# A change to a kernel

A Trainium2 kernel in raw Bass. Each change is traced through the code before it is run; then its result is given, and at the end why.

## The inputs

From the reference program:

~~~python
D_MODEL = 1024
BATCH = 1
SEQ = 512
DEPTH = 2
CTX_LEN = 256
GRID_W = 64
N_EVEN = (DEPTH + 1) // 2
N_ODD = DEPTH // 2
N_ADA = 9
D_FF = 2816
HY_WIDTH = 512
RG_WIDTH = 512
EV_IN = 3 * HY_WIDTH + 2 * RG_WIDTH
EV_MIX = HY_WIDTH + RG_WIDTH
HY_SHORT = 3
HY_EMB = 33
HY_BANDS = (HY_EMB - 1) // 2
HY_FILT_HIDDEN = 64
HY_TARGET = 1e-2
HY_DECAY_PCT_SHORT = 0.3
HY_DECAY_PCT_LONG = 1.5
HY_MAX_DECAY = math.log(HY_TARGET) / HY_DECAY_PCT_SHORT
HY_MIN_DECAY = math.log(HY_TARGET) / HY_DECAY_PCT_LONG
HY_SHIFT = 0.05
RG_CONV = 4
RG_PAD_L = 2
RG_PAD_R = 1
RG_BLOCKS = 8
RG_BLOCK_DIM = RG_WIDTH // RG_BLOCKS
RG_C = 8.0
MLA_HEADS = 16
MLA_Q_LORA = 768
MLA_KV_LORA = 256
MLA_NOPE = 64
MLA_ROPE = 32
MLA_V = 64
MLA_IN = MLA_Q_LORA + MLA_KV_LORA + MLA_ROPE
MLA_SCALE = (MLA_NOPE + MLA_ROPE) ** -0.5
ROPE_AXIS_PAIRS = MLA_ROPE // 4
ROPE_BASE = 10000.0
Q_BLOCK = 128
ALPHA = (2.0 * DEPTH) ** 0.25
BETA = (8.0 * DEPTH) ** -0.25
LN_EPS = 1e-6
RMS_EPS = 1e-6
~~~

The reference program's inputs, by name, type and shape:

~~~text
x: float32 [1, 512, 1024]
c: float32 [1, 1024]
ctx: float32 [1, 256, 1024]
c_ctx: float32 [1024]
ada_w: float32 [2, 1024, 9216]
ada_b: float32 [2, 9216]
ln_g: float32 [2, 3, 1024]
ln_b: float32 [2, 3, 1024]
ffn_w_in: float32 [2, 2, 1024, 5632]
ffn_w_out: float32 [2, 2, 2816, 1024]
ev_w_in: float32 [1, 1024, 2560]
ev_w_out: float32 [1, 1024, 1024]
hy_conv_w: float32 [1, 3, 1536]
hy_conv_b: float32 [1, 1536]
hy_filt_w1: float32 [1, 33, 64]
hy_filt_b1: float32 [1, 64]
hy_filt_w2: float32 [1, 64, 64]
hy_filt_b2: float32 [1, 64]
hy_filt_w3: float32 [1, 64, 1024]
hy_sin_freq: float32 [1, 2, 64]
hy_bias: float32 [1, 512]
rg_conv_w: float32 [1, 4, 512]
rg_conv_b: float32 [1, 512]
rg_a_w: float32 [1, 2, 8, 64, 64]
rg_a_b: float32 [1, 2, 512]
rg_x_w: float32 [1, 2, 8, 64, 64]
rg_x_b: float32 [1, 2, 512]
rg_lambda: float32 [1, 2, 512]
mla_w_in: float32 [1, 1024, 1056]
mla_q_norm: float32 [1, 768]
mla_kv_norm: float32 [1, 256]
mla_w_q_up: float32 [1, 768, 1536]
mla_w_kv_up: float32 [1, 256, 2048]
mla_w_out: float32 [1, 1024, 1024]
~~~

## The kernel

This version passes the check below. Parts that the changes do not touch are left out, as marked.

~~~python
import math
from contextlib import ExitStack
import numpy as np
import concourse.bass as bass
from concourse import mybir
P = 128
D = 1024
KC = D // P
LAT, CTX = 512, 256
TOK = LAT + CTX
# ... lines 11 to 17 stand in the diff
DEPTH = 2
N_ADA = 9
NM = DEPTH * N_ADA * KC
# ... lines 21 to 27 left out
HC = HY // P
# ... lines 29 to 52 left out
VEC = {}
# ... lines 54 to 91 left out
VT = -(-VROWS // P)
# ... lines 93 to 102 left out
def build(nc, A, out):
    stack = ExitStack()
    def sem(name):
        return nc.alloc_semaphore(name)
    BASE = 16512
    free = [BASE]
    def sb(name, shape, dt=F32, at=None):
        size = 4 * int(np.prod(shape[1:]))
        if at is None:
            at = free[0]
            free[0] += -(-size // 32) * 32
        assert at + size <= 229344, (name, at + size - 229344)
        return nc.alloc_sbuf_tensor_at(name, list(shape), dt, offset=at)
    X = sb("X", [P, KC, TOK])
# ... lines 117 to 122 left out
    WHI = {s: sb(f"WHI{s}", [P, 2048], F32R) for s in "AB"}
    WLO = {s: sb(f"WLO{s}", [P, 2048], F32R) for s in "AB"}
    r1 = free[0]
    WHI["W"] = sb("WHIW", [P, 2048], F32R)
    WLO["W"] = sb("WLOW", [P, 2048], F32R)
# ... lines 128 to 134 stand in the diff
    VECS = sb("VECS", [P, VT * P])
    MOD = sb("MOD", [P, NM, 2])
    NCOEF = DEPTH * 3
    CG = sb("CG", [P, NCOEF + 1, KC, 2])
    CB = sb("CB", [P, NCOEF + 1, KC, 2])
    AG = sb("AG", [P, NCOEF + 1, KC])
    AB = sb("AB", [P, NCOEF + 1, KC])
    GATE = sb("GATE", [P, DEPTH * 3, KC, 2])
    ID = sb("ID", [P, P])
    ONES = sb("ONES", [P, P])
    EPS = sb("EPS", [P, 1])
# ... lines 146 to 151 left out
    ADA = [sb(f"ADA{s}", [P, D]) for s in range(ADA_RING)]
# ... lines 153 to 269 left out
    OUT = sb("OUT", [P, LAT // P, D], F32, at=h_at)
    KF = nc.dram_tensor("filter_spectra", (LB + CB_, P, 2, HY), F32, kind="Internal").ap()
    PSALL = nc.alloc_psum_tensor("PSALL", [P, 8, 512], F32)
    PS = [PSALL[:, b, :] for b in range(8)]
# ... lines 274 to 283 left out
    silu = {s: sem(f"silu_{s}") for s in "AB"}
    mul = {s: sem(f"mul_{s}") for s in "AB"}
# ... lines 286 to 293 stand in the diff
    pad_zero, conv, mx_taken = sem("pad_zero"), sem("conv"), sem("mx_taken")
    ut_pe, ut_ok = sem("ut_pe"), sem("ut_ok")
# ... lines 296 to 298 left out
    r_in, r_sq, r_m, r_b, r_scan, r_y, y_rg = (sem(f"r_{n}") for n in ("in", "sq", "m", "b", "scan", "y", "y_rg"))
# ... lines 300 to 306 left out
        sem(n) for n in ("rot_in", "v_in", "v_hi", "v_lo", "v_pe", "v_th", "v_tl", "kr", "krp"))
# ... lines 308 to 310 left out
        sem(n) for n in ("q_pe", "k_pe", "q_rot", "q_hi", "q_lo", "k_ev", "k_hi", "k_lo"))
    s_pe, s_max, s_nb, s_exp, s_inv, s_norm, t_pe, pt_hi, pt_lo, av_pe, o_tmp, o_add = (
        sem(n) for n in ("s_pe", "s_max", "s_nb", "s_exp", "s_inv", "s_norm", "t_pe", "pt_hi", "pt_lo", "av_pe", "o_tmp", "o_add"))
# ... lines 314 to 324 left out
    plan = {}
    def stage(name, **steps):
        plan[name] = Counts(**count)
        for k, v in steps.items():
            count[k] += v
    def ffn_plan(name, S, ada=0):
        stage(name, ada=ada, q=6 * FI, A=S * FI, B=S * FI, W=KC * S * FI, evac=KC * S * FI, g=FI, gB=FI - 1 + S, gs=S * FI)
    def ln_plan(name, S):
        stage(name, ln=S, h=KC * S)
# ... lines 334 to 379 left out
    MLA_UNITS = {2: ("W", 0, 2, 0), 3: ("A", 3, 5, 3), 4: ("B", 2, 4, 0)}
    def KR_PARTS(raw, t):
        src = raw[:, 0:KC * ROPE].rearrange("p (k n) -> p k n", k=KC)
        dst = t[:, 0:KC * 2 * ROPE].rearrange("p (k n) -> p k n", k=KC)
        halves = lambda x: x.rearrange("p k (a f j) -> p k a f j", a=2, f=2)
# ... lines 385 to 429 left out
    HALVED = ('ln4', 'final')
    LN_PARTS = {"h0": 2, "ln0": 2, "ln1": 2, "ln2": 2, "ln3": 2, "ln4": 1, "final": 1}
    def parts_of(name):
        return 2 if name in HALVED else LN_PARTS[name]
    def part(name, a):
        if name in HALVED:
            return CTX * a, CTX, 0
        s = ORDER[LN_PARTS[name]][a]
        return *SEGS[s], s
    def h_slot(name, a, m):
        h = plan[name].h
        if name in HALVED:
            return H32[:, m % 4 // 2, CTX * (m % 2):CTX * (m % 2) + CTX], (h + KC * a + m - 3 if KC * a + m >= 4 else h)
        if LN_PARTS[name] == 2 and a == 0:
# ... lines 444 to 456 stand in the diff
        lo, n, _ = part(name, a)
        return SQ4[m][:, :] if name == "ln4" and a == 0 else SQ[:, m, lo:lo + n]
    block = stack.enter_context(nc.Block())
    @block.sync
    def _(sp):
        rows = {}
        for name, src in (("ada_b", A["ada_b"].rearrange("l (r n) -> (l r) n", n=P)),
                          ("c", A["c"].rearrange("a (r n) -> (a r) n", n=P)),
                          ("c_ctx", A["c_ctx"].rearrange("(r n) -> r n", n=P)),
                          ("ln_g", A["ln_g"].rearrange("l j (r n) -> (l j r) n", n=P)),
                          ("ln_b", A["ln_b"].rearrange("l j (r n) -> (l j r) n", n=P)),
                          ("hy_conv_w", A["hy_conv_w"].rearrange("l j (r n) -> (l j r) n", n=P)),
# ... lines 469 to 480 left out
        for n, src in enumerate((A["hy_filt_b1"][0], A["hy_filt_b2"][0], A["hy_sin_freq"][0, 0], A["hy_sin_freq"][0, 1])):
            sp.dma_start(FVEC[:, n:n + 1], src.rearrange("(p a) -> p a", a=1)).then_inc(flt_in, 16)
        for dst, src in ((FEATS, A["feats"]), (FW1, A["hy_filt_w1"][0]), (FW2, A["hy_filt_w2"][0]), (FW3, A["hy_filt_w3"][0])):
# ... lines 484 to 493 left out
        def ffn_load(w_in, w_out, slot, u, half, q, i=0):
# ... lines 495 to 553 left out
        sp.wait_ge(lo_done, plan["ev_out"].q)
# ... lines 555 to 558 left out
        sp.wait_ge(pe["A"], plan["ev_out"].A)
        sp.wait_ge(pe["B"], plan["ev_out"].B)
# ... lines 561 to 593 left out
        for n, at in enumerate(MLA_COLS):
# ... lines 595 to 599 left out
            if n == 1:
                sp.wait_ge(evac, plan["ln2"].evac)
# ... lines 602 to 627 left out
        for e, (t, half) in enumerate(FIN_TILES):
# ... lines 629 to 633 left out
    def _(pool):
        pool.memset(ID[:, :], 0.0).then_inc(const_ok, 1)
        pool.memset(ONES[:, :], 1.0).then_inc(const_ok, 1)
        pool.memset(EPS[:, :], LN_EPS).then_inc(const_ok, 1)
# ... lines 638 to 654 left out
        def add_chunks(name, S, a, evicted):
            lo, n, _ = part(name, a)
# ... lines 657 to 789 left out
    def _(act):
# ... lines 791 to 827 left out
        def h_make(j, name, a, m):
            lo, n, s = part(name, a)
            h32, free = h_slot(name, a, m)
            if free:
                act.wait_ge(h_lo, free)
            act.activation(h32, X[:, m, lo:lo + n], ACT.Identity, bias=CB[:, j, m, s:s + 1],
                           scale=CG[:, j, m, s:s + 1]).then_inc(ln_h32, 1)
            act.wait_ge(ln_h32, plan[name].h + KC * a + m + 1)
            act.activation(HHI[:, m, lo:lo + n], h32, ACT.Copy).then_inc(h_hi, 1)
        def split_hi(slot, half, q, i, wait_pe):
# ... lines 838 to 840 left out
            act.activation(WHI[slot][:, 1024 * half:1024 * half + 1024], RAW[raw_slot(q)][:, :],
                           ACT.Copy).then_inc(hi_done, 1)
# ... lines 843 to 888 left out
        def wide(name, ada, nxt):
# ... lines 890 to 900 left out
            def gate_hi(slot, i):
                act.wait_ge(mul[slot], p.gs + 2 * (i + 1))
                act.wait_ge(pe["W"], p.W + 2 * KC * i)
                act.activation(GHI[slot][:, :], GM[slot][:, :], ACT.Copy).then_inc(ghi[slot], 1)
            def first_copy(slot, i):
                v = seven(name, slot, i)
                act.wait_ge(mul["BA"["AB".index(slot)]], p.gs + 2 * (i if slot == "A" else i + 1))
                act.wait_ge(g_pe, 5 * v + 1)
                act.activation(P1[:, :], PS[0 if slot == "A" else 3][:, 0:HALF], ACT.Copy).then_inc(g_p1, 1)
# ... lines 910 to 917 left out
            def raw_hi(n, q, i, taken):
                act.wait_ge(raw_in[raw_slot(q)], raw_value(q, i))
                act.wait_ge(*taken)
                act.activation(WSH[:, 0:2, :], RAW[raw_slot(q)][:, :].rearrange("p (a n) -> p a n", a=2),
                               ACT.Copy).then_inc(g_hi, 1)
# ... lines 923 to 926 left out
            def second_hi(n, q, i, taken):
                act.wait_ge(raw_in[raw_slot(q + 1)], raw_value(q + 1, i))
                act.wait_ge(*taken)
                act.activation(WSH[:, 6, :], RAW[raw_slot(q + 1)][:, 512:1024], ACT.Copy).then_inc(g_hi, 1)
# ... lines 931 to 953 left out
            def t_high(dst, src, count):
                act.wait_ge(t_mix, 28 * blk + count)
                act.activation(dst, src, ACT.Copy).then_inc(t_hi, 1)
# ... lines 957 to 1010 left out
        def next_unit(name, slot):
            p, n = plan[name], "AB".index(slot)
            if name == "mla_in" and slot == "B":
                act.wait_ge(raw_in[raw_slot(p.q + 2)], raw_value(p.q + 2))
                act.wait_ge(pe["B"], p.B)
                for src, dst in KR_PARTS(RAW[raw_slot(p.q + 2)], WHI["B"]):
                    x = act.activation(dst, src, ACT.Copy)
# ... lines 1018 to 1020 left out
            for half in range(2):
                split_hi(slot, half, p.q + 2 * n + half, 0, used if used else None)
# ... lines 1023 to 1039 stand in the diff
                act.activation(ROOT1[:, 0:1], EPS[:, 0:1], ACT.Sqrt)
                mean(0)
# ... lines 1042 to 1050 stand in the diff
            def h(a, m):
                act.wait_ge(ln_n, KC * (p.ln + a) + m + 1)
                h_make(j, name, a, m)
            if name == "ln4":
                next_unit(nxt, "A")
            mean(0)
            for m in range(KC):
                square(0, m)
            if name == "ln1":
# ... lines 1060 to 1062 left out
            root(0)
            if name == "ln4":
                act.wait_ge(pe["W"], plan["ffn3"].W)
            if parts_of(name) == 2:
                for m in range(KC):
                    if m == 5 and name != "ln1":
# ... lines 1069 to 1079 left out
        def even_mixer():
# ... lines 1081 to 1087 left out
            def decays(n):
# ... lines 1089 to 1097 left out
                for s in range(2):
                    lo, w = GSEGS[s]
                    act.wait_ge(gate_pe, 2 * n + s + 1)
                    for v, (dst, bias) in enumerate(((RR, ab), (IG[n % 3], xb))):
                        act.activation(dst[:, lo:lo + w], gate_bank(s, v), ACT.Sigmoid,
                                       bias=VECS[:, bias + col:bias + col + 1]).then_inc(r_sig, 1)
# ... lines 1104 to 1106 left out
                act.activation(AA[n % 2][:, :], RR[:, :], ACT.Exp, scale=SPL[:, 6, col:col + 1]).then_inc(r_exp, 1)
                act.activation(TH[n % 2][:, :], RR[:, :], ACT.Tanh, scale=SPL[:, 7, col:col + 1]).then_inc(r_tanh, 1)
            def root(n):
                act.wait_ge(r_m, n + 1)
                act.activation(TH[n % 2][:, :], TH[n % 2][:, :], ACT.Sqrt).then_inc(r_sqrt, 1)
            pad = 0
            for u in range(10):
# ... lines 1114 to 1126 left out
                if u == 9:
                    for t in range(TB):
                        act.wait_ge(ut_pe, t + 1)
                        act.activation(ut_tile(t), PS[t % 3][:, :], ACT.Copy).then_inc(ut_ok, 1)
                for s in range(2):
                    for half in range(2):
# ... lines 1133 to 1137 left out
                        else:
# ... lines 1139 to 1141 left out
                            act.activation(PAD[k % 3][:, LAG + lo:LAG + lo + n], src, ACT.Copy).then_inc(mx_taken, 1)
# ... lines 1143 to 1181 left out
        def odd_mixer():
            p = plan["mla_in"]
            def in_split(u):
                slot, free, _, _ = MLA_UNITS[u]
# ... lines 1186 to 1191 left out
            def root(e, rs, lo, n, width, last):
                act.wait_ge(mr_pe, last)
                act.activation(rs[:, lo:lo + n], PS[6 + e % 2][:, 0:n], ACT.Sqrt, bias=EPS[:, 0:1], scale=1.0 / width)\
                    .then_inc(mr_std, 1)
            qn = VEC["mla_q_norm"][0]
            def queries_in(u):
                slot, _, done, b = MLA_UNITS[u]
                act.wait_ge(pe[slot], {"A": p.A, "B": p.B, "W": p.W}[slot] + done)
                for half in range(2):
                    c = 2 * (u - 2) + half
                    act.activation(QNH[:, c, :], PS[b + half][:, :], ACT.Identity, bias=ZERO[:, 0:1],
                                   scale=VECS[:, qn + c:qn + c + 1]).then_inc(qc_hi, 1)
                    square(2 * KVC + 2 * (u - 2) + half, PS[b + half][:, :], LAT)
            def values(t):
                act.wait_ge(v_pe, t + 1)
                act.activation(VALL[:, 4 * (t % 2):4 * (t % 2) + 4, :, t // 2, 0, :],
                               PS[V_BANKS[t % 4]][:, :].rearrange("p (i z n) -> p i z n", i=4, z=2), ACT.Copy).then_inc(v_th, 1)
            in_split(2)
            act.wait_ge(pe["A"], p.A + 3)
            for s in range(2):
                lo, n = SEGS[s]
                for half in range(2):
                    src = PS[half][:, 0:LAT] if s == 0 else PS[2][:, CTX * half:CTX * half + CTX]
                    act.activation(KV[:, half, lo:lo + n], src, ACT.Copy).then_inc(m_taken, 1)
# ... lines 1216 to 1221 left out
            act.activation(KRT[NOPE:QD, LAT:TOK], PS[5][0:ROPE, 0:CTX], ACT.Copy).then_inc(m_taken, 1)
# ... lines 1223 to 1228 left out
            for to in (0, ROPE, QD):
                act.activation(KRT[to:to + ROPE, :], KRT[NOPE:QD, :], ACT.Copy).then_inc(krp, 1)
            for e, (T, chunks, lo, n, rs, width) in enumerate(RMS):
                for c in range(chunks):
                    act.wait_ge(mr_n, e * KVC + c + 1)
                    act.activation(KVH[:, c, lo:lo + n], T[:, c, lo:lo + n], ACT.Copy).then_inc(mr_hi, 1)
            queries_in(3)
            act.wait_ge(v_in, 16 * KVC)
            act.activation(WVH[:, :, :], VRAW[:, :, :], ACT.Copy).then_inc(v_hi, 1)
            queries_in(4)
            act.wait_ge(krp, 5)
            act.activation(KH[0][NOPE:P, :], KRT[NOPE:P, :], ACT.Copy).then_inc(krp, 1)
# ... lines 1241 to 1340 left out
        def result(a, m):
            row = VEC["ln_b"][0] + KC * (DEPTH * 3 - 1) + m
            tok = slice(CTX * a, CTX * a + CTX)
            act.wait_ge(ln_n, KC * (plan["final"].ln + a) + m + 1)
            act.activation(X[:, m, tok], X[:, m, tok], ACT.Identity, bias=VECS[:, row:row + 1], scale=1.0).then_inc(fin_x, 1)
        def result_out(e):
            t, half = FIN_TILES[e]
            act.wait_ge(fin_tr, e + 1)
            act.activation(OUT[:, t, 512 * half:512 * half + 512], PS[FIN_BANKS[e]][:, :], ACT.Copy).then_inc(fin_cp, 1)
# ... lines 1350 to 1359 left out
    def _(dve):
        dve.memset(AG[:, 0, :], ALPHA).then_inc(coef_ok, 1)
        dve.memset(AB[:, 0, :], 0.0).then_inc(coef_ok, 1)
        for t in range(VT):
            dve.wait_ge(tr_done, t + 1)
            dve.tensor_copy(VECS[:, t * P:(t + 1) * P], PS[t % 2][:, 0:P]).then_inc(tr_taken, 1)
# ... lines 1366 to 1453 left out
        def coefs(j, shift, ln=None):
# ... lines 1455 to 1478 left out
        def low(name, a, m):
            lo, n, _ = part(name, a)
# ... lines 1481 to 1483 left out
        def residual(name, S, j):
            for a in range(parts_of(name)):
                lo, n, _ = part(name, a)
                for m in range(KC):
                    dve.wait_ge(ln_h32, plan[name].h + KC * a + m + 1)
                    dve.tensor_scalar(X[:, m, lo:lo + n], X[:, m, lo:lo + n], AG[:, j, m:m + 1],
                                      AB[:, j, m:m + 1], ALU.mult, ALU.add).then_inc(ln_x, 1)
# ... lines 1491 to 1507 stand in the diff
                norm(name, 2, 0, m)
            early = 0 if name == "ln1" else 2
# ... lines 1510 to 1521 left out
        def ln_end(name, S):
            a = parts_of(name) - 1
            inverse(name, S, a)
# ... lines 1525 to 1534 left out
        def ffn(name, S, j, ada, t0, then, nxt, tables=None):
# ... lines 1536 to 1553 left out
            def accumulate(i, e):
# ... lines 1555 to 1559 left out
                dve.scalar_tensor_tensor(X[:, m, lo:lo + n], down_bank(m, s, S), GATE[:, j, m, s:s + 1],
                                         X[:, m, lo:lo + n], ALU.mult, ALU.add).then_inc(evac, 1)
            dve.wait_ge(ln_x, p.h)
# ... lines 1563 to 1580 left out
            def last_chunk(s, m):
                lo, n = SEGS[s]
                dve.wait_ge(pe["W"], p.W + KC * S * (FI - 1) + (KC if s == 0 else 0) + m + 1)
                dve.scalar_tensor_tensor(X[:, m, lo:lo + n], last_bank(s, m), GATE[:, j, m, s:s + 1],
                                         X[:, m, lo:lo + n], ALU.mult, ALU.add).then_inc(evac, 1)
            def half_chunk(a, m):
                lo, n, _ = part(then, a)
# ... lines 1588 to 1590 left out
                dve.scalar_tensor_tensor(X[:, m, lo:lo + n], half_bank(a, m), GATE[:, j, m, 0:1],
                                         X[:, m, lo:lo + n], ALU.mult, ALU.add).then_inc(evac, 1)
# ... lines 1593 to 1603 left out
            if S == 1:
# ... lines 1605 to 1608 left out
                for m in range(3):
                    half_chunk(1, m)
                for m in range(KC):
# ... lines 1612 to 1617 stand in the diff
            for e, s in enumerate(ORDER[2]):
                lo, n = SEGS[s]
                dve.wait_ge(silu["B"], p.gs + S * (FI - 1) + e + 1)
# ... lines 1621 to 1632 left out
            for m in range(4):
                center(then, 2, 0, m)
# ... lines 1635 to 1641 left out
        def wide(name, j, ada, t0, then, nxt, tables=None):
# ... lines 1643 to 1662 left out
            def accumulate(i, e):
# ... lines 1664 to 1666 left out
                dve.scalar_tensor_tensor(X[:, m, lo:lo + n], down_bank(m, s, 2), GATE[:, j, m, s:s + 1],
                                         X[:, m, lo:lo + n], ALU.mult, ALU.add).then_inc(evac, 1)
# ... lines 1669 to 1673 left out
                dve.tensor_tensor(GM[slot][:, HALF:TOK], PS[1 if slot == "A" else 4][:, 0:HALF], P1[:, :],
                                  ALU.add).then_inc(g_add, 1)
            def gate_first(slot, i):
                dve.wait_ge(g_pe, 5 * seven(name, slot, i) + 3)
                dve.tensor_tensor(GM[slot][:, 0:HALF], PS[2 if slot == "A" else 5][:, 0:HALF], P1[:, :],
                                  ALU.add).then_inc(g_add, 1)
            def third_sum(slot, i):
                v = seven(name, slot, i)
                dve.wait_ge(mul["BA"["AB".index(slot)]], p.gs + 2 * (i if slot == "A" else i + 1))
                dve.wait_ge(g_pe, 5 * v + 4)
                dve.wait_ge(g_add, 7 * v + 1)
                dve.tensor_tensor(U3[:, :], PS[0 if slot == "A" else 3][:, 0:HALF], GM[slot][:, HALF:TOK],
                                  ALU.add).then_inc(g_add, 1)
# ... lines 1687 to 1690 left out
                dve.tensor_tensor(GM[slot][:, HALF:TOK], PS[1 if slot == "A" else 4][:, 0:HALF], GM[slot][:, HALF:TOK],
                                  ALU.add).then_inc(g_add, 1)
            def up_second(slot, i):
                v = seven(name, slot, i)
                dve.tensor_tensor(P1[:, :], PS[1 if slot == "A" else 4][:, 0:HALF], U3[:, :], ALU.add).then_inc(g_add, 1)
# ... lines 1696 to 1699 left out
                dve.tensor_tensor(U3[:, :], PS[2 if slot == "A" else 5][:, 0:HALF], U3[:, :], ALU.add).then_inc(g_add, 1)
# ... lines 1701 to 1706 left out
                dve.tensor_tensor(GM[slot][:, HALF:TOK], PS[0 if slot == "A" else 3][:, 0:HALF], GM[slot][:, HALF:TOK],
                                  ALU.add).then_inc(g_add, 1)
# ... lines 1709 to 1791 left out
            def blocks_mixed(k):
# ... lines 1793 to 1798 left out
                done = mixed(dve.tensor_tensor(two, hi[:, y, right], lo[:, y, right], ALU.add), 6 * k + 3)
                dve.wait_ge(t_mix, done)
                done = mixed(dve.tensor_tensor(one, three, one, ALU.subtract), 6 * k + 4)
                dve.wait_ge(t_mix, done)
                done = mixed(dve.tensor_tensor(three, two, three, ALU.subtract), 6 * k + 5)
# ... lines 1804 to 1811 left out
            def fourth(k):
                x, y = slice(2 * k, 2 * k + 2), slice(4 + 2 * k, 6 + 2 * k)
                t, at = HL32[:, x, HALF:TOK], 12 + 4 * k
                done = mixed(dve.tensor_tensor(t, HHI[:, y, 0:HALF].bitcast(F32), HLO[:, y, 0:HALF].bitcast(F32), ALU.add), at + 1)
                dve.wait_ge(t_mix, done)
                done = mixed(dve.tensor_tensor(t, t, TH_[2][k][:, :, :].bitcast(F32), ALU.subtract), at + 2)
                dve.wait_ge(t_mix, done)
                done = mixed(dve.tensor_tensor(t, t, TL_[2][k][:, :, :].bitcast(F32), ALU.subtract), at + 3)
# ... lines 1820 to 1823 left out
            def rebuild_mix(k):
# ... lines 1825 to 1827 left out
                done = mixed(dve.tensor_tensor(t, HHI[:, x, 0:HALF].bitcast(F32), HLO[:, x, 0:HALF].bitcast(F32), ALU.add),
                             20 + 4 * k + 1)
                dve.wait_ge(t_mix, done)
                done = mixed(dve.tensor_tensor(t, t, TH_[1][k][:, :, :].bitcast(F32), ALU.add), 20 + 4 * k + 2)
# ... lines 1832 to 1969 left out
        def even_mixer():
# ... lines 1971 to 1980 left out
            def convolve(k, dst):
                kind, c = CONVS[k]
                taps, at, n, bias = ((4, VEC["rg_conv_w"][0], HC, VEC["rg_conv_b"][0]) if kind == "rg" else
# ... lines 1984 to 2145 left out
        def odd_out():
            b = plan["mla_out"]
            def chunk(m, a=None):
                u, half = m // 2, m % 2
                slot, free = MLA_OUT[u]
                lo, n = SEGS[0] if a is None else (CTX * a, CTX)
                src = PS[MLA_OUT_BANK[m, a]]
                dve.wait_ge(pe[slot], {"A": b.A, "B": b.B, "W": b.W}[slot] + free + 2 * (a or 0) + half + 1)
                dve.scalar_tensor_tensor(X[:, m, lo:lo + n], src[:, 0:n], GATE[:, 4, m, 0:1], X[:, m, lo:lo + n],
                                         ALU.mult, ALU.add).then_inc(evac, 1)
# ... lines 2156 to 2187 left out
        def odd_mixer():
# ... lines 2189 to 2203 left out
            def rms_scale(e, rs, lo, n):
                dve.wait_ge(mr_std, e + 1)
                dve.reciprocal(rs[:, lo:lo + n], rs[:, lo:lo + n]).then_inc(mr_rs, 1)
# ... lines 2207 to 2265 left out
            for i in range(PAIRS):
                more = i + 1 < PAIRS
                for s in range(8):
# ... lines 2269 to 2273 left out
                    dve.tensor_reduce(st[:, 0:1], SC_(g), mybir.AxisListType.X, ALU.max).then_inc(s_max, 1)
# ... lines 2275 to 2279 left out
                    dve.reciprocal(st[:, 3:4], st[:, 2:3]).then_inc(s_inv, 1)
# ... lines 2281 to 2290 left out
            odd_out()
        odd_mixer()
        ln_end("ln4", 1)
# ... lines 2294 to 2304 stand in the diff
            dve.wait_ge(fin_tr, e + 1)
            dve.tensor_copy(OUT[:, t, 512 * half:512 * half + 512], PS[FIN_BANKS[e]][:, :]).then_inc(fin_cp2, 1)
    @block.tensor
    def _(te):
        te.wait_ge(const_ok, 6)
        te.wait_ge(vin_in, 16 * len(vec_pieces()))
        for t in range(VT):
# ... lines 2312 to 2314 left out
            te.transpose(PS[t % 2][:, 0:r], VIN[0:r, t, :], ID[0:r, 0:r]).then_inc(tr_done, 1)
# ... lines 2316 to 2399 left out
        def product(out, parts, k_of, x_hi, x_lo, wait=None):
            ks = len(parts)
            for k, (w_hi, w_lo) in enumerate(parts):
                if wait is not None:
                    wait(k)
# ... lines 2405 to 2408 left out
        def sums(name, S, a, evicted, ms=None):
            lo, n, _ = part(name, a)
# ... lines 2411 to 2427 stand in the diff
            for slot in "AB":
# ... lines 2429 to 2438 stand in the diff
                        if k == 0 and a == 0:
                            te.wait_ge(lo_done, lo_at[slot] + half + 1)
                        out = PS[b + half][0:M, lo:lo + n] if s == 0 else PS[b + 2][0:M, CTX * half:CTX * half + CTX]
                        hi, low = w[slot][0][:, half, k, :], w[slot][1][:, half, k, :]
                        te.matmul(out, hi, HHI[:, k, lo:lo + n], start=(k == 0), stop=False)
                        te.matmul(out, hi, HLO[:, k, lo:lo + n], start=False, stop=False)
                        last[slot] = te.matmul(out, low, HHI[:, k, lo:lo + n], start=False, stop=(k == KC - 1))
# ... lines 2446 to 2454 stand in the diff
                    columns(0, [(slot, 1)])
                columns(parts_of(ln) - 1, [(slot, half) for half in range(halves[slot])])[slot].then_inc(pe[slot], done[slot])
        def ffn(name, S, ada, ln, then):
            p = plan[name]
            def up(slot, i, between=None, last=False):
# ... lines 2460 to 2465 left out
                for s in ORDER[S] if last else range(S):
                    if s == 1 and between is not None:
                        between()
                    lo, n = SEGS[s]
                    for part in range(2):
                        ctx_bank = 2 if last else b + 2
                        out = PS[b + part][:, 0:LAT] if s == 0 else PS[ctx_bank][:, part * CTX:part * CTX + CTX]
                        def wait(k, s=s, part=part):
                            if s == (ORDER[S][0] if last else 0) and k == 0:
                                te.wait_ge(lo_done, q + part + 1 + 6 * i)
                            if last and s == 1 and k == 0 and part == 0:
                                te.wait_ge(mul["A"], p.gs + S * (i + 1))
                            if k == 0 and part == 0 and slot == "B" and S == 2 and s == (0 if last else 1):
                                te.wait_ge(evac, p.evac + KC * S * i)
                        x = product(out, [(w[0][:, part, k, :], w[1][:, part, k, :]) for k in range(KC)], None,
                                    lambda k: HHI[:, k, lo:lo + n], lambda k: HLO[:, k, lo:lo + n], wait)
# ... lines 2482 to 2500 left out
            def last_down():
# ... lines 2502 to 2508 left out
                def chunk(s, m, bank, lo=None):
                    lo, n = SEGS[s] if lo is None else (lo, CTX)
                    product(bank, [(w[0][:, c, m, :], w[1][:, c, m, :]) for c in range(2)], None,
                            lambda c: GHI["AB"[c]][:, lo:lo + n], lambda c: GLO["AB"[c]][:, lo:lo + n]).then_inc(pe["W"], 1)
                if S == 1:
# ... lines 2514 to 2524 left out
                    for a in range(2):
                        for m in range(0 if a else 6, KC):
                            te.wait_ge(evac, e0 + KC * a + m - 3)
# ... lines 2528 to 2534 stand in the diff
                        te.wait_ge(evac, e0 + m - 3)
                    chunk(1, m, last_bank(1, m))
                te.wait_ge(glo["B"], p.gB + FI + 1)
                for m in range(KC):
                    if m >= 2:
                        te.wait_ge(evac, e0 + KC + max(0, m - 3))
# ... lines 2541 to 2548 stand in the diff
                def early():
                    te.wait_ge(mul["B"], p.gs + S * i)
                    ada_n[0] = p.ada + i - 1
                    ada_products(p.ada + i - 1, range(ADA_RING))
                up("A", i, between=early if ada else None)
# ... lines 2554 to 2557 left out
            first_pair(name, S, ln, {"A": p.q, "B": p.q + 2}, {"A": 2 * P, "B": 2 * P}, {"A": S, "B": S})
# ... lines 2559 to 2566 left out
        def wide(name, ada, ln, then):
# ... lines 2568 to 2570 left out
            def rebuilt(out, w, s, part, wait):
                lo, n = SEGS[s]
                for at, k in enumerate((4, 5, 0, 1, 2, 3, 6, 7)):
                    if at == 0:
                        wait(0)
# ... lines 2576 to 2589 left out
            def up_classic(slot, i, q, between=None, last=False):
# ... lines 2591 to 2593 left out
                for s in ORDER[2] if last else range(2):
# ... lines 2595 to 2597 left out
                    for part in range(2):
                        ctx_bank = 2 if last else b + 2
                        out = PS[b + part][:, 0:LAT] if s == 0 else PS[ctx_bank][:, part * CTX:part * CTX + CTX]
                        def wait(k, s=s, part=part):
                            if k == 0:
                                te.wait_ge(lo_done, q + part + 1)
                            if last and s == 1 and part == 0 and k == 0:
                                te.wait_ge(mul["A"], p.gs + 2 * (i + 1))
                            if k == 0 and part == 0 and slot == "B" and s == (0 if last else 1):
                                te.wait_ge(evac, p.evac + 2 * KC * i - (0 if last else KC))
                        if last:
                            x = rebuilt(out, [t[:, part, :, :] for t in w], s, part, wait)
                        else:
                            x = product(out, [(w[0][:, part, k, :], w[1][:, part, k, :]) for k in range(KC)], None,
                                        lambda k: HHI[:, k, lo:lo + n], lambda k: HLO[:, k, lo:lo + n], wait)
# ... lines 2613 to 2621 left out
            def up(slot, i, q, between=None, bias=None):
# ... lines 2623 to 2627 left out
                if bias is not None:
                    te.wait_ge(mod_ok, bias)
# ... lines 2630 to 2709 left out
            for m in range(KC):
                if m >= 2:
                    te.wait_ge(evac, e0 + KC + max(0, m - 3))
# ... lines 2713 to 2722 stand in the diff
            out = PS[b + half][:, 0:LAT] if s == 0 else PS[b + 2][:, CTX * half:CTX * half + CTX]
            te.wait_ge(lo_done, lo_at + half + 1)
            def moving(part, k):
# ... lines 2726 to 2732 stand in the diff
            te.wait_ge(conv, CONV_END[c])
            if n or s:
                te.wait_ge(r_sig, 4 * n + 2 * s)
# ... lines 2736 to 2739 left out
        def turned_product(first, last):
            te.wait_ge(mx_taken, 4 * 9)
            te.wait_ge(conv, CONV_END[11])
            for t in range(first, last):
# ... lines 2744 to 2746 left out
                for c in range(HC):
                    at = GSEGS[s][0] + b * P
                    x = te.transpose(PS[t % 3][:, c * P:(c + 1) * P], U[:, c, at:at + P], ID[:, :])
# ... lines 2750 to 2768 left out
        def even_out(ready):
            p, order = plan["ev_out"], [4, 5, 6, 7, 0, 1, 2, 3]
            for n, slot in enumerate("AB"):
                for s in range(2):
                    for half in range(2):
                        x = unit_product("ev_out", slot, p.q + 2 * n, half, s, order, ready if n == 0 and half == 0 else None)
                        if s == 0 or half == 1:
                            x.then_inc(pe[slot], 1)
            for n, slot in enumerate("AW"):
                te.wait_ge(evac, p.evac + 4 * (n + 1))
                for half in range(2):
                    x = unit_product("ev_out", slot, p.q + 4 + 2 * n, half, 1, order)
                x.then_inc(pe[slot], 1)
            context = lambda m: p.evac + (8 if m < 4 else m + 5)
# ... lines 2783 to 2791 stand in the diff
        def odd_products():
            p = plan["mla_out"]
            def chunk(m, a=None, ks=(0, KC), between=None):
                u, half = m // 2, m % 2
                slot = MLA_OUT[u][0]
                lo, n = SEGS[0] if a is None else (CTX * a, CTX)
                out = PS[MLA_OUT_BANK[m, a]][:, 0:n]
                w = [t[slot][:, :].rearrange("p (s k n) -> p s k n", k=KC, s=2) for t in (WHI, WLO)]
                te.wait_ge(lo_done, p.q + 2 * u + half + 1)
                for k in range(*ks):
                    if a is None:
                        te.wait_ge(och_lo, k + 1)
                    if between is not None and k == 4:
                        between()
                    te.matmul(out, w[0][:, half, k, :], OHI[k][:, lo:lo + n], start=(k == 0), stop=False)
                    te.matmul(out, w[0][:, half, k, :], OLO[k][:, lo:lo + n], start=False, stop=False)
                    x = te.matmul(out, w[1][:, half, k, :], OHI[k][:, lo:lo + n], start=False, stop=(k == KC - 1))
                if ks[1] == KC:
                    x.then_inc(pe[slot], 1)
            evicted = lambda a: lambda m: p.evac + (m + 1 if m < 4 else m + 4 * a + 1)
            return chunk, evicted
        def odd_out(chunk, evicted):
            p = plan["mla_out"]
            for m in range(4):
                chunk(m, None, (KC - 1, KC))
            te.wait_ge(t_pe, 8 * PAIRS)
            te.wait_ge(pt_lo, 8 * PAIRS)
            chunk(4, 0)
            chunk(5, 0)
            chunk(6, 0)
            te.wait_ge(evac, p.evac + 2)
            chunk(7, 0)
# ... lines 2824 to 2834 stand in the diff
            def forward(n):
                k, b = FREQ[n]
# ... lines 2837 to 2880 left out
        def odd_mixer():
# ... lines 2882 to 2889 left out
            def queries_in(u):
                slot, _, _, b = MLA_UNITS[u]
# ... lines 2892 to 2982 left out
            chunk, evicted = odd_products()
# ... lines 2984 to 2995 left out
            for i in range(PAIRS):
                more = i + 1 < PAIRS
                for s in range(8):
# ... lines 2999 to 3014 left out
                    if not more and s >= 5:
                        if s == 5:
                            te.wait_ge(q_rot, MH)
                        chunk(0, None, (2 * s - 10, 2 * s - 8))
            turn(8 * PAIRS - 2)
            te.wait_ge(s_exp, 8 * PAIRS - 1)
            chunk(0, None, (6, 7))
            chunk(1, None, (0, 3))
            turn(8 * PAIRS - 1)
            chunk(1, None, (3, 7))
# ... lines 3025 to 3027 left out
            chunk(2, None, (0, 7))
            for n in range(2):
                outputs(e + 1, n)
            te.wait_ge(s_exp, 8 * PAIRS)
            chunk(3, None, (0, 7))
# ... lines 3033 to 3040 stand in the diff
                te.wait_ge(fin_cp, e - 5)
            for m in range(4):
                x = te.transpose(PS[FIN_BANKS[e]][:, m * P:(m + 1) * P], X[:, 4 * half + m, t * P:(t + 1) * P], ID[:, :])
# ... lines 3044 to 3065 left out
~~~

## The check

Each version is built for the chip and then run in the instruction-level simulator with its race detector on. The run must end, and the outputs must be finite and agree with the reference within bounds. A version can fail by a data race, a semaphore race, a deadlock, NaN or inf, wrong values, a read of memory that it has not written, or a refusal by the build. The simulator fills memory that was never written with NaN and refuses most reads of bytes that still belong to an earlier tile.

## Change 1, to the kernel above

~~~diff
--- before.py
+++ after.py
@@ -11,7 +11,7 @@
 SEGS = ((0, LAT), (LAT, CTX))
 HALF = TOK // 2
 ORDER = {2: (1, 0), 1: (0,)}
-X_ADDED = {1: 7, 0: 4}
+X_ADDED = {1: 5, 0: 4}
 D_FF = 2816
 FC = D_FF // P
 FI = FC // 2
@@ -128,7 +128,9 @@
     GM = {s: sb(f"GM{s}", [P, TOK]) for s in "AB"}
     GHI = {s: sb(f"GHI{s}", [P, TOK], F32R) for s in "AB"}
     GLO = {s: sb(f"GLO{s}", [P, TOK], F32R) for s in "AB"}
-    MU = sb("MU", [P, TOK])
+    MUC = sb("MUC", [P, 2, P])
+    RSC = sb("RSC", [P, 2, P])
+    PAD_ = sb("PAD_", [P, 2 * P])
     RSTD = sb("RSTD", [P, TOK])
     H32 = sb("H32", [P, 2, LAT])
     r1_end = free[0]
@@ -286,8 +288,8 @@
     ghi = {s: sem(f"ghi_{s}") for s in "AB"}
     glo = {s: sem(f"glo_{s}") for s in "AB"}
     evac = sem("evac")
-    ln_add, ln_sum, ln_var, ln_mu, ln_cen, ln_sq, ln_std, ln_rstd, ln_n, ln_h32, ln_x = (
-        sem(f"ln_{n}") for n in ("add", "sum", "var", "mu", "cen", "sq", "std", "rstd", "n", "h32", "x"))
+    ln_add, ln_sum, ln_var, ln_mu, ln_mean, ln_cen, ln_sq, ln_std, ln_rstd, ln_root, ln_n, ln_h32, ln_x = (
+        sem(f"ln_{n}") for n in ("add", "sum", "var", "mu", "mean", "cen", "sq", "std", "rstd", "root", "n", "h32", "x"))
     flt_in, tab_in, kf_out = sem("flt_in"), sem("tab_in"), [sem(f"kf_out{n}") for n in range(2)]
     f_pe, f_sin, f_dve, f_win, f_filt, f_spec = (sem(f"f_{n}") for n in ("pe", "sin", "dve", "win", "filt", "spec"))
     spl = sem("spl")
@@ -444,13 +446,19 @@
             return H32[:, m % 4 // 2, CTX * (m % 2):CTX * (m % 2) + CTX], (h + m - 3 if m >= 4 else h)
         first = h + KC * a
         return H32[:, m % 2, :], (first + m - 1 if m >= 2 else first)
-    STAT_BANKS = {"ln0": (3, 4), "ln1": (7, 6), "ln2": (3, 4), "ln3": (3, 4), "ln4": (6, 7), "final": (0, 1)}
+    SUM_BANKS = {"ln0": (4, 6), "ln1": (6, 6), "ln2": (4, 6), "ln3": (4, 6), "ln4": (6, 6), "final": (3, 1)}
+    WIDE_BANKS = {"ln0": (3, 7), "ln1": (7, 3), "ln2": (3, 7), "ln3": (3, 7), "ln4": (7, 5), "final": (4, 0)}
     def adds(name, a):
         return X_ADDED[part(name, a)[2]] - 1, sum(X_ADDED[part(n, b)[2]] - 1 for n in LN_PARTS for b in range(parts_of(n))
                                                   if n != "h0" and plan[n].ln + b < plan[name].ln + a)
-    def stat_bank(name, a):
-        _, n, s = part(name, a)
-        return PS[STAT_BANKS[name][a if name in HALVED else s]][:, 0:n]
+    def quarter(name, a):
+        return part(name, a)[1] // 4
+    def sum_bank(name, a):
+        return PS[SUM_BANKS[name][a]][:, 0:quarter(name, a)]
+    def wide_bank(name, a):
+        return PS[WIDE_BANKS[name][a]][:, 0:part(name, a)[1]]
+    def compact(t, name, a):
+        return t[:, a, 0:quarter(name, a)]
     FIN_BANKS = (2, 3, 4, 5, 6, 7, 2, 3)
     FIN_TILES = [(2 * a + t, half) for a in range(2) for half in range(2) for t in range(2)]
     def squares_at(name, a, m):
@@ -1023,17 +1031,15 @@
         def layernorm(name, S, j, nxt):
             p = plan[name]
             def mean(a):
-                lo, n, _ = part(name, a)
                 act.wait_ge(ln_sum, p.ln + a + 1)
-                act.activation(MU[:, lo:lo + n], stat_bank(name, a), ACT.Copy, scale=1.0 / D).then_inc(ln_mu, 1)
+                act.activation(compact(MUC, name, a), sum_bank(name, a), ACT.Copy, scale=1.0 / D).then_inc(ln_mu, 1)
             def square(a, m):
                 lo, n, _ = part(name, a)
                 act.wait_ge(ln_cen, KC * (p.ln + a) + m + 1)
                 act.activation(squares_at(name, a, m), X[:, m, lo:lo + n], ACT.Square).then_inc(ln_sq, 1)
             def root(a):
-                lo, n, _ = part(name, a)
                 act.wait_ge(ln_var, p.ln + a + 1)
-                act.activation(RSTD[:, lo:lo + n], stat_bank(name, a), ACT.Sqrt, bias=EPS[:, 0:1],
+                act.activation(compact(RSC, name, a), sum_bank(name, a), ACT.Sqrt, bias=EPS[:, 0:1],
                                scale=1.0 / D).then_inc(ln_std, 1)
             if name == "final":
                 act.wait_ge(const_ok, 6)
@@ -1042,9 +1048,8 @@
                 for m in range(KC):
                     square(0, m)
                 mean(1)
+                root(0)
                 for m in range(KC):
-                    if m == KC // 2:
-                        root(0)
                     square(1, m)
                 root(1)
                 return
@@ -1491,17 +1496,17 @@
         def center(name, S, a, m):
             lo, n, _ = part(name, a)
             if m == 0:
-                dve.wait_ge(ln_mu, plan[name].ln + a + 1)
-            dve.tensor_tensor(X[:, m, lo:lo + n], X[:, m, lo:lo + n], MU[:, lo:lo + n], ALU.subtract).then_inc(ln_cen, 1)
+                dve.wait_ge(ln_mean, plan[name].ln + a + 1)
+            dve.tensor_tensor(X[:, m, lo:lo + n], X[:, m, lo:lo + n], wide_bank(name, a), ALU.subtract).then_inc(ln_cen, 1)
         def inverse(name, S, a):
-            lo, n, _ = part(name, a)
             dve.wait_ge(ln_std, plan[name].ln + a + 1)
-            dve.reciprocal(RSTD[:, lo:lo + n], RSTD[:, lo:lo + n]).then_inc(ln_rstd, 1)
-            dve.wait_ge(ln_rstd, plan[name].ln + a + 1)
-            dve.wait_ge(ln_sq, KC * (plan[name].ln + a + 1))
+            dve.reciprocal(compact(RSC, name, a), compact(RSC, name, a)).then_inc(ln_rstd, 1)
         def norm(name, S, a, m):
             lo, n, _ = part(name, a)
-            dve.tensor_tensor(X[:, m, lo:lo + n], X[:, m, lo:lo + n], RSTD[:, lo:lo + n], ALU.mult).then_inc(ln_n, 1)
+            if m == 0:
+                dve.wait_ge(ln_root, plan[name].ln + a + 1)
+                dve.wait_ge(ln_sq, KC * (plan[name].ln + a + 1))
+            dve.tensor_tensor(X[:, m, lo:lo + n], X[:, m, lo:lo + n], wide_bank(name, a), ALU.mult).then_inc(ln_n, 1)
         def context(name, evict):
             inverse(name, 2, 0)
             for m in range(3):
@@ -1612,6 +1617,7 @@
                     center(then, 1, 0, m)
                     if m + 3 < KC:
                         half_chunk(1, m + 3)
+                inverse(then, 1, 0)
                 for m in range(KC):
                     center(then, 1, 1, m)
                 return
@@ -2294,11 +2300,14 @@
         residual("ln4", 1, 5)
         ffn("ffn3", 1, 5, 0, 0, "final", None)
         for a in range(2):
-            inverse("final", 1, a)
+            if a:
+                inverse("final", 1, a)
             lo, n, _ = part("final", a)
+            dve.wait_ge(ln_root, plan["final"].ln + a + 1)
+            dve.wait_ge(ln_sq, KC * (plan["final"].ln + a + 1))
             for m in range(KC):
                 row = VEC["ln_g"][0] + KC * (DEPTH * 3 - 1) + m
-                dve.scalar_tensor_tensor(X[:, m, lo:lo + n], X[:, m, lo:lo + n], VECS[:, row:row + 1], RSTD[:, lo:lo + n],
+                dve.scalar_tensor_tensor(X[:, m, lo:lo + n], X[:, m, lo:lo + n], VECS[:, row:row + 1], wide_bank("final", a),
                                          ALU.mult, ALU.mult).then_inc(ln_n, 1)
         for e in range(4, len(FIN_TILES)):
             t, half = FIN_TILES[e]
@@ -2411,17 +2420,35 @@
             count, done = adds(name, a)
             for m in [0] + list(range(count + 1, KC)) if ms is None else ms:
                 te.wait_ge(*((ln_add, done + count) if m == 0 else (evac, evicted(m))))
-                x = te.matmul(stat_bank(name, a), ONES[:, :], RSTD[:, lo:lo + n] if m == 0 else X[:, m, lo:lo + n],
-                              start=(m == 0), stop=(m == KC - 1))
+                if m == 0 and a == 1 and SUM_BANKS[name][0] == SUM_BANKS[name][1]:
+                    te.wait_ge(ln_std, plan[name].ln + 1)
+                x = column_sums(name, a, m, RSTD[:, lo:lo + n] if m == 0 else X[:, m, lo:lo + n])
             if m == KC - 1:
                 x.then_inc(ln_sum, 1)
-        def variance(name, S, a):
-            lo, n, _ = part(name, a)
+        def column_sums(name, a, m, src):
+            w = quarter(name, a)
+            for q in range(4):
+                x = te.matmul(sum_bank(name, a)[32 * q:32 * q + 32, :], ONES[:, 0:32], src[:, w * q:w * q + w],
+                              start=(m == 0), stop=(m == KC - 1))
+            return x
+        def spread(name, a, t):
+            w = quarter(name, a)
+            for q in range(4):
+                x = te.matmul(wide_bank(name, a)[:, w * q:w * q + w], ID[:, 32 * q:32 * q + 1].broadcast_to([P, P]),
+                              compact(t, name, a), start=True, stop=True)
+            return x
+        def mean_out(name, a):
             te.wait_ge(ln_mu, plan[name].ln + a + 1)
-            for m in range(KC):
+            spread(name, a, MUC).then_inc(ln_mean, 1)
+        def root_out(name, a):
+            te.wait_ge(ln_rstd, plan[name].ln + a + 1)
+            spread(name, a, RSC).then_inc(ln_root, 1)
+        def variance(name, S, a, ms=range(KC)):
+            for m in ms:
                 te.wait_ge(ln_sq, KC * (plan[name].ln + a) + m + 1)
-                x = te.matmul(stat_bank(name, a), ONES[:, :], squares_at(name, a, m), start=(m == 0), stop=(m == KC - 1))
-            x.then_inc(ln_var, 1)
+                x = column_sums(name, a, m, squares_at(name, a, m))
+            if m == KC - 1:
+                x.then_inc(ln_var, 1)
         def first_pair(name, S, ln, lo_at, widths, done):
             h = plan[ln].h
             w = {}
@@ -2429,10 +2456,12 @@
                 M = widths[slot]
                 w[slot] = [t[slot][:, 0:KC * M].rearrange("p (s k n) -> p s k n", k=KC, s=M // P if M > P else 1)
                            for t in (WHI, WLO)]
-            def columns(a, outs):
+            def columns(a, outs, after=None):
                 lo, n, s = part(ln, a)
                 last = {}
                 for k in range(KC):
+                    if after and k:
+                        after(k - 1)
                     te.wait_ge(h_lo, h + KC * a + k + 1)
                     for slot, half in outs:
                         b, M = 0 if slot == "A" else 3, min(widths[slot], P)
@@ -2446,9 +2475,10 @@
                 return last
             halves = {slot: w[slot][0].shape[1] for slot in "AB"}
             if parts_of(ln) == 2 and ln != "h0":
-                columns(0, [(slot, 0) for slot in "AB"])
-                variance(ln, 2, 1)
-                columns(0, [(slot, 1) for slot in "AB" if halves[slot] > 1])
+                columns(0, [(slot, 0) for slot in "AB"], lambda k: mean_out(ln, 1) if k == 0 else None)
+                columns(0, [(slot, 1) for slot in "AB" if halves[slot] > 1],
+                        lambda k: variance(ln, 2, 1, (2 * k, 2 * k + 1)) if k < 4 else None)
+                root_out(ln, 1)
             for slot in "AB":
                 if ln == "h0":
                     columns(0, [(slot, 0)])
@@ -2528,7 +2558,14 @@
                             chunk(0, m, half_bank(a, m), CTX * a)
                             if a == 1 and m == 1:
                                 sums(then, 1, 0, lambda m: e0 + m + 1)
+                            if a == 1 and m == 2:
+                                mean_out(then, 0)
                     sums(then, 1, 1, lambda m: e0 + KC + m + 1)
+                    variance(then, 1, 0)
+                    mean_out(then, 1)
+                    root_out(then, 0)
+                    variance(then, 1, 1)
+                    root_out(then, 1)
                     return
                 for m in range(KC):
                     if m >= 4:
@@ -2541,8 +2578,12 @@
                     chunk(0, m, last_bank(0, m))
                     if m == 0:
                         sums(then, 2, 0, lambda m: e0 + m + 1)
-                    if m == 4:
+                    if m == 1:
+                        mean_out(then, 0)
+                    if m == 5:
                         variance(then, 2, 0)
+                    if m == 6:
+                        root_out(then, 0)
                 sums(then, 2, 1, lambda m: e0 + KC + m + 1)
             ada_n = [None]
             def body(i, ada=False, last=False):
@@ -2713,10 +2754,14 @@
                 down_product(m, 0, LAT, last_bank(0, m)).then_inc(pe["W"], 1)
                 if m == 0:
                     sums(then, 2, 0, lambda m: e0 + m + 1)
-                if m == 4:
+                if m == 1:
+                    mean_out(then, 0)
+                if m == 5:
                     variance(then, 2, 0)
+                if m == 6:
+                    root_out(then, 0)
             sums(then, 2, 1, lambda m: e0 + KC + m + 1)
-        def unit_product(name, slot, lo_at, half, s, order, wait=None, heads=None):
+        def unit_product(name, slot, lo_at, half, s, order, wait=None, heads=None, after=None):
             lo, width = SEGS[s]
             b = 0 if slot == "A" else 3
             w = [t[slot][:, :].rearrange("p (s k n) -> p s k n", k=KC, s=2) for t in (WHI, WLO)]
@@ -2726,7 +2771,7 @@
                 return heads[part][k][:, lo:lo + width] if heads else (HHI, HLO)[part][:, k, lo:lo + width]
             return product(out, [(w[0][:, half, k, :], w[1][:, half, k, :]) for k in order], None,
                            lambda k: moving(0, order[k]), lambda k: moving(1, order[k]),
-                           (lambda k: wait(order[k], s)) if wait else None)
+                           (lambda k: wait(order[k], s)) if wait else (lambda k: after(k - 1)) if after else None)
         def gates(n, s):
             c = n // 2
             te.wait_ge(bd_in[n % 2], 64 * (n // 2 + 1))
@@ -2783,9 +2828,9 @@
             latent = lambda m: p.evac + (8 if m < 4 else m + 9)
             unit_product("ev_out", "A", p.q + 4, 0, 0, order).then_inc(pe["A"], 1)
             sums("ln1", 2, 0, context)
-            unit_product("ev_out", "A", p.q + 4, 1, 0, order).then_inc(pe["A"], 1)
+            unit_product("ev_out", "A", p.q + 4, 1, 0, order, after=lambda k: mean_out("ln1", 0) if k == 0 else None).then_inc(pe["A"], 1)
             variance("ln1", 2, 0)
-            unit_product("ev_out", "W", p.q + 6, 0, 0, order).then_inc(pe["W"], 1)
+            unit_product("ev_out", "W", p.q + 6, 0, 0, order, after=lambda k: root_out("ln1", 0) if k == 3 else None).then_inc(pe["W"], 1)
             sums("ln1", 2, 1, latent, (0, 4, 5))
             unit_product("ev_out", "W", p.q + 6, 1, 0, order).then_inc(pe["W"], 1)
             sums("ln1", 2, 1, latent, (6, 7))
@@ -2824,11 +2869,12 @@
             te.wait_ge(evac, p.evac + 3)
             te.wait_ge(o_add, 2 * MH)
             chunk(4, 1, between=lambda: sums("ln4", 2, 0, evicted(0)))
+            mean_out("ln4", 0)
             te.wait_ge(evac, p.evac + 4)
             chunk(5, 1)
             te.wait_ge(evac, p.evac + 6)
             chunk(6, 1, between=lambda: variance("ln4", 2, 0))
-            chunk(7, 1)
+            chunk(7, 1, between=lambda: root_out("ln4", 0))
             sums("ln4", 2, 1, evicted(1))
         def even_mixer():
             even_in()
@@ -3033,8 +3079,6 @@
             odd_out(chunk, evicted)
         odd_mixer()
         ffn("ffn3", 1, 0, "ln4", "final")
-        variance("final", 1, 0)
-        variance("final", 1, 1)
         for e, (t, half) in enumerate(FIN_TILES):
             te.wait_ge(fin_x, KC * (t // 2) + 4 * half + 4)
             if e >= 6:
~~~

### Trace

1. Hunks in order.
- `X_ADDED[1]` goes from 7 to 5.
- `MU` [P,768] becomes `MUC`, `RSC`, `PAD_`.
- New semaphores `ln_mean`, `ln_root`.
- `STAT_BANKS` becomes `SUM_BANKS`, `WIDE_BANKS`; helpers `quarter`, `compact`.
- ACT `mean`/`root`: sum bank to `MUC`/`RSC`.
- ACT "final": `root(0)` precedes `square(1, m)`.
- DVE `center`/`norm` read `wide_bank`; `inverse` works on `RSC` and loses two waits.
- DVE ffn, S=1: `inverse(then, 1, 0)` added.
- DVE final scaling: reads `wide_bank`, waits `ln_root`, `ln_sq`.
- PE `sums`, `variance` use `column_sums`; new `spread`, `mean_out`, `root_out`.
- `columns` gains `after`; `first_pair` reordered.
- `last_down` (S=1, S=2) and `wide`: new calls, `variance` moves to m=5.
- `unit_product` gains `after`; `even_out`, `odd_out` get calls.
- The two closing `variance("final")` calls leave with their waits.

2. Space: three tiles of 1024 bytes against 3072 for `MU`. Later offsets do not move.

3. Values. Latent part: n=512, w=128. `column_sums` q=0 writes partitions 0-31 with sums of tokens 0-127; q=3 writes 96-127 with tokens 384-511. `mean` reads all 128 partitions, columns 0:w, all written. In `spread`, lhsT[k,m] = ID[k,32q], so out[m,c] = t[32q,c] lands at column wq+c on every partition. Context: w=64, four quarters cover 256. `RSC` is written by `root`, inverted in place, then spread. `adds` gives count 4 for s=1, so `sums` runs m = 0,5,6,7 with stop at 7; `add_chunks` is left out. The arithmetic equals the old form.

4. Accumulation flags. Do four `start=True` matmuls in one bank spoil each other? The Trainium skill, "PSUM — Partial Sum Buffer", states that first_mm clears bits only on the quadrants written and that groups in different quadrants are independent. Each q owns a quadrant. In `spread` each matmul has start and stop and adds nothing; clearing leaves data in place.

5. Legality. Outputs start at partitions 0, 32, 64, 96 with M=32, K=128. The Trainium skill, "TensorE: Matmul & The Clock Gate", lists those four column positions and measures 4×4 packing, but also notes a quadrant-3 fault in the XBUS table. Column tiles share rows, so no row-tile conflict arises. On a step-0 fp32 stationary operand (`broadcast_to([P, P])`) the Trainium skill does not say; this remains open. DVE ops take one PSUM input each; the scalar `VECS` is in SBUF.

6. Sum bank reuse. `variance` lost `te.wait_ge(ln_mu, ...)`. Can it overwrite the bank under `mean`? In every path `mean_out(name, a)`, which holds that same wait, precedes `variance(a)` on PE: m=1 before m=5; k=0 of the first `columns` before the second; final 0 and 1 likewise. For ln1 and ln4 both parts use bank 6, and `te.wait_ge(ln_std, plan[name].ln + 1)` holds part 1 until `root(0)` has finished.

7. Wide bank reuse. `root_out` overwrites the bank that `center` reads. Chain: `ln_rstd` ← `ln_std` ← `ln_var` ← `ln_sq` up to m=7 ← `ln_cen` up to m=7. All eight centers have completed. `norm` at m=0 waits `ln_root` and `ln_sq`, which restores the dropped wait protecting `square`'s read of X. The dropped `ln_rstd` wait now stands in `root_out`, the only reader.

8. Wide banks against `first_pair`. Context products go to banks 2 and 5, latent A to 0,1, latent B to 3,4. ln0/2/3: part 1 sits in 6,7, clear. Part 0's bank 3 and ln1 part 1's bank 3 meet latent B. The loop `for slot in "AB"` runs A's `columns` first, whose k=7 trip waits `h_lo >= h+16`; each count follows `h_make`, gated on `ln_n`. B writes bank 3 after the last norm. ln4: s=0, banks 0,3,1,4; statistics in 6,7,5 stay apart.

9. Banks against the chunk products. `last_bank`, `half_bank`, `MLA_OUT_BANK` are left out. For ln1 `unit_product` is printed: A in 0-2, W in 3-5, so 6 and 7 are free, and bank 3 is first written by `mean_out("ln1", 1)` behind `ln_mu`, after `sums` waited evac+16. For ln0 part 1, `mean_out` into bank 7 follows the last evac in the same way. Bank 6 at m=0 waits only `ln_add`; a clash there depends on `last_bank`.

10. Final transposes. `FIN_TILES` e=0..3: (0,0),(1,0),(0,1),(1,1) in banks 2,3,4,5. e=1 writes bank 3, the part-0 sum bank, last read by `root(0)`, which PE passed through `ln_rstd`. e=2 writes bank 4, read by the part-0 scaling; it waits `fin_x >= 8`, and `result(0,7)` waited all eight `ln_n`. Banks 0 and 1 of part 1 are absent from `FIN_BANKS`.

11. Cycles in "final", L = plan.ln. PE: sums(0) at m=1, `mean_out(0)` at m=2 gives ln_mean L+1. DVE has done `half_chunk(1,0..2)`, then centers; chunk m=7 needs evac e0+12, given after center m=0. sums(1) needs e0+16, given at m=4. ACT: squares(0), `mean(1)`, `root(0)`. PE `variance(0)`, `mean_out(1)`. DVE `inverse(0)`, centers(1). PE `root_out(0)`, `variance(1)`; ACT `root(1)`; DVE scales part 0, then `inverse(1)`; PE `root_out(1)`. Each wait is met by work already issued, and `inverse` still runs twice, keeping `ln_rstd` at L+2.

12. Cycles for S=2. `context` runs `inverse`, then `norm` 0..2 directly, so `ln_root` is needed at once. `root_out` follows chunk m=6, which waits `evac >= e0+KC+3`; `variance` follows m=5, needing e0+10. DVE must evict three latent chunks before `context`. The lines deciding this (1635-1641 and the twin in `wide`) are left out. In `first_pair`, `mean_out(ln, 1)` sits behind `h_lo >= h+1` and `lo_done`; the DVE and ACT order around it is left out as well. For ln1 and ln4 `root_out` carries no new evac need beyond evac+6 already passed.

13. Semaphores. `ln_mean` and `ln_root` are incremented only by PE matmuls, once per part, in part order 0 then 1; matmuls complete in program order, so the increment on q=3 covers all four. `variance` in pieces (0,1)…(6,7) increments only at m=7. In `unit_product`, `after(k-1)` with k=0 passes -1 and does nothing.

14. Weighing. No printed line gives a certain fault. Possible ones, in order of meeting: a build refusal of the broadcast stationary operand or the partition-96 output; a deadlock if fewer than three latent chunks are evicted before `context`; a bank clash through the unseen bank maps. The riskiest printed access is the e=2 transpose into bank 4, closed by `te.wait_ge(fin_x, KC * (t // 2) + 4 * half + 4)`. The forecast is a pass, with moderate confidence.

Verdict before the run: it passes the check (chance of passing: 56 in 100).

### Result

The version passed the check. It also gave the right result on a Trainium2 chip.

## Why change 1 passed

A near version deadlocked:

~~~text
DeadlockException: Deadlock detected!
simulate(): machine quiescent with 42 timeline(s) still parked — deadlock:
  core 0 I-20470: parked on SemWait { wait: SyncWait { sync_type: semaphore, id: 140, ant_name: Some("ln_rstd"), wait_mode: sem_ge_imm, wait_value: Some(11), wait_reg: None }, receive_overhead_ns: 29 }
  core 0 I-20606: parked on SemWait { wait: SyncWait { sync_type: semaphore, id: 96, ant_name: Some("barrier_Pool_Activation_PE_DVE_SP_gather"), wait_mode: sem_ge_imm, wait_value: Some(4), wait_reg: None }, receive_overhead_ns: 8 }
[cut]
~~~

From that version to this one:

~~~diff
--- before.py
+++ after.py
@@ -447,5 +447,5 @@
         first = h + KC * a
         return H32[:, m % 2, :], (first + m - 1 if m >= 2 else first)
-    SUM_BANKS = {"ln0": (4, 6), "ln1": (6, 6), "ln2": (4, 6), "ln3": (4, 6), "ln4": (6, 6), "final": (3, 3)}
+    SUM_BANKS = {"ln0": (4, 6), "ln1": (6, 6), "ln2": (4, 6), "ln3": (4, 6), "ln4": (6, 6), "final": (3, 1)}
     WIDE_BANKS = {"ln0": (3, 7), "ln1": (7, 3), "ln2": (3, 7), "ln3": (3, 7), "ln4": (7, 5), "final": (4, 0)}
     def adds(name, a):
@@ -1049,7 +1049,6 @@
                     square(0, m)
                 mean(1)
+                root(0)
                 for m in range(KC):
-                    if m == KC // 2:
-                        root(0)
                     square(1, m)
                 root(1)
@@ -1619,4 +1618,5 @@
                     if m + 3 < KC:
                         half_chunk(1, m + 3)
+                inverse(then, 1, 0)
                 for m in range(KC):
                     center(then, 1, 1, m)
@@ -2301,5 +2301,6 @@
         ffn("ffn3", 1, 5, 0, 0, "final", None)
         for a in range(2):
-            inverse("final", 1, a)
+            if a:
+                inverse("final", 1, a)
             lo, n, _ = part("final", a)
             dve.wait_ge(ln_root, plan["final"].ln + a + 1)
@@ -2560,8 +2561,8 @@
                             if a == 1 and m == 2:
                                 mean_out(then, 0)
+                    sums(then, 1, 1, lambda m: e0 + KC + m + 1)
                     variance(then, 1, 0)
+                    mean_out(then, 1)
                     root_out(then, 0)
-                    sums(then, 1, 1, lambda m: e0 + KC + m + 1)
-                    mean_out(then, 1)
                     variance(then, 1, 1)
                     root_out(then, 1)
~~~

The tightest place is the PE order in "final", where `root_out` parks on `te.wait_ge(ln_rstd, plan[name].ln + a + 1)` and DVE's `inverse` is the printed increment of `ln_rstd`.

The near version's message shows a wait for `ln_rstd` to reach 11. Two parts each for ln0 to ln4 give 10, so 11 fits `root_out(then, 0)` of "final" (`ln_plan` calls not printed). There PE issued `root_out(then, 0)` before `sums(then, 1, 1, ...)` and `mean_out(then, 1)`. DVE reached `inverse("final", 1, a)` only after `ffn` returned, behind `center(then, 1, 1, m)`, which waits on `ln_mean` for part 1. That increment stood behind the parked PE wait. ACT was held too: `mean(1)` waits on `ln_sum` for part 1 and preceded `root(0)`.

Rule, from the code: a wait holds its engine's stream, so its increment must not depend on work behind it. Here PE issues `sums(then, 1, 1, ...)` and `mean_out(then, 1)` ahead of `root_out(then, 0)`, ACT runs `root(0)` before any `square(1, m)`, and DVE runs `inverse(then, 1, 0)` before the part-1 centers.

The new PE order needs distinct sum banks for the two parts of "final", here `"final": (3, 1)`. With (3, 3), `sums` for part 1 would wait on `ln_std` ahead of the `variance(then, 1, 0)` that feeds it (not run). The chip run gave the right result.

The trace in hindsight. Step 11 decided it by following the "final" waits across PE, ACT and DVE, the place where the near version deadlocked. It did not note that distinct sum banks 3 and 1 keep the `ln_std` wait out of `sums`. Step 12's figure evac+6 is too low: before `root_out`, the part-0 `sums` on PE had already waited for `p.evac + 8` in ln4 (`evicted(0)` at m=7) and `p.evac + 12` in ln1 (`context` at m=7). Its point that `root_out` adds no new evac wait stands.

Left-out lines carried step 3 (`add_chunks`), step 9 (bank maps), step 12 (DVE order around `context`) and part of step 8 (`h_lo` following `h_make`). The result settles the open doubts of step 14: the build accepted the broadcast stationary operand and the partition-96 output, the chip gave right values with both, no deadlock arose around `context`, and the race detector found no bank clash.

To carry over. When a raw Bass change adds PE steps that wait on ACT or DVE results in mid-stream, follow each new wait to its increment and check that no engine must first pass a wait fed by a PE instruction issued later. Include waits switched on by a table condition, such as two parts sharing a PSUM bank.
